# A change to a kernel

A Trainium2 kernel in raw Bass. Each change is traced through the code before it is run; then its result is given, and at the end why.

## The inputs

From the reference program:

~~~python
D_MODEL = 1024
BATCH = 1
SEQ = 256
DEPTH = 2
CTX_LEN = 256
GRID_W = 64
N_MOD = 6
CONV_DIM = 512
CONV_K = 31
MLA_HEADS = 8
Q_LORA = 384
KV_LORA = 256
QK_NOPE = 64
QK_ROPE = 32
V_HEAD = 64
QK_HEAD = QK_NOPE + QK_ROPE
AXIS_PAIRS = QK_ROPE // 4
ROPE_THETA = 10000.0
SOFTMAX_SCALE = 1.0 / math.sqrt(QK_HEAD)
Q_BLOCK = 128
GMLP_DIM = 512
GMLP_GROUPS = 8
GMLP_GROUP_DIM = GMLP_DIM // GMLP_GROUPS
CHUNK = 128
N_BRANCH = 3
COL_Q = 2 * CONV_DIM
COL_KV = COL_Q + Q_LORA
COL_KR = COL_KV + KV_LORA
COL_GM = COL_KR + QK_ROPE
COL_GATE = COL_GM + 2 * GMLP_DIM
IN_DIM = COL_GATE + N_BRANCH * D_MODEL
D_FF = 2816
N_EXPERTS = 8
TOP_K = 2
D_FF_EXPERT = 3584
MOE_BLOCK = 128
N_DENSE_LAYERS = (DEPTH + 1) // 2
N_MOE_LAYERS = DEPTH // 2
RMS_EPS = 1e-6
LN_EPS = 1e-5
kernel_name = "hybrid_conv_mla_gmlp_moe_dit"
~~~

The reference program's inputs, by name, type and shape:

~~~text
x: float32 [1, 256, 1024]
c: float32 [1, 1024]
ctx: float32 [1, 256, 1024]
c_ctx: float32 [1024]
w_mod: float32 [2, 1024, 6144]
b_mod: float32 [2, 6144]
norm_g: float32 [2, 4, 1024]
w_in: float32 [2, 1024, 5792]
b_gate: float32 [2, 3072]
conv_dw: float32 [2, 31, 512]
conv_db: float32 [2, 512]
conv_ln_g: float32 [2, 512]
conv_ln_b: float32 [2, 512]
w_conv_out: float32 [2, 512, 1024]
q_norm_g: float32 [2, 384]
w_uq: float32 [2, 384, 768]
kv_norm_g: float32 [2, 256]
w_ukv: float32 [2, 256, 1024]
w_attn_out: float32 [2, 512, 1024]
gmlp_ln_g: float32 [2, 512]
gmlp_ln_b: float32 [2, 512]
w_spatial: float32 [2, 8, 128, 128]
b_spatial: float32 [2, 8, 128]
w_gmlp_out: float32 [2, 512, 1024]
w_out: float32 [2, 1024, 1024]
ffn_w13: float32 [1, 1024, 5632]
ffn_w2: float32 [1, 2816, 1024]
router_w: float32 [1, 1024, 8]
moe_w13: float32 [1, 8, 1024, 7168]
moe_w2: float32 [1, 8, 3584, 1024]
~~~

## The kernel

This version passes the check below. Parts that the changes do not touch are left out, as marked.

~~~python
from contextlib import ExitStack
import numpy as np
import concourse.bass as bass
from concourse import mybir
F32 = mybir.dt.float32
F32R = mybir.dt.float32r
I32 = mybir.dt.int32
U32 = mybir.dt.uint32
ACT = mybir.ActivationFunctionType
ALU = mybir.AluOpType
AX = mybir.AxisListType
P = 128
D = 1024
KD = D // P
LAT = 256
TOK = 512
LAYERS = 2
HEADS = 8
QK_HEAD = 96
NOPE = 64
VH = 64
# ... lines 22 to 35 left out
TAPS_UNIT = (2, 3)
# ... lines 37 to 49 left out
HN = FFE // NB
# ... lines 51 to 69 left out
ESPLIT = 6
BLOCKS_MIN, BLOCKS_MAX = 4, 11
BLOCKS = BLOCKS_MAX + 1
VECS = 6
# ... lines 74 to 77 left out
MOD_COL = 256
def plan():
    chunks, accs = [], []
    for L in range(LAYERS):
        for t in ("kv0", "kv1", "kr", "q0", "q1", "q2"):
            chunks.append((t, L))
            accs.append((t, L))
        for i in range(4):
            for s in ("cg", "ca"):
                chunks.append((s, L, i))
                accs.append((s, L, i))
        chunks.append(("uk", L))
        accs += [("uk", L, j) for j in range(4)]
        chunks.append(("uv", L))
        accs += [("uv", L, t) for t in range(4)]
# ... lines 93 to 98 stand in the diff
                accs.append((s, L, i))
        for f in range(8):
            for key, fed in [(("gate", L, f, b), [("gate", L, f, b)]) for b in range(3)] + [
                    (("br", L, f), [("br", L, f, 0), ("br", L, f, 1)]), (("brg", L, f), [("br", L, f, 2)])]:
                chunks.append(key)
                accs += fed
        for f in range(8):
            chunks.append(("out", L, f))
            accs.append(("out", L, f))
# ... lines 108 to 122 left out
CHUNK, ACC, PART = plan()
# ... lines 124 to 130 left out
    def next(self, s, k=1):
        self.n[s] = self.n.get(s, 0) + k
        return self.n[s]
def build(nc, A, out):
    with ExitStack() as ctx:
        at = [16512]
        def place(name, shape, dt, where=None):
            size = 4 * int(np.prod(shape[1:]))
            if where is None:
                where = at[0]
                at[0] += (size + 31) // 32 * 32
            return nc.alloc_sbuf_tensor_at(name, shape, dt, offset=where)
        def sem(name):
            return ctx.enter_context(nc.semaphore(name))
        hres = place("hres", [P, KD, TOK], F32)
        par = [place(f"par{L}", [P, NPAR], F32) for L in range(LAYERS)]
        ident = place("ident", [P, P], F32)
        ones = place("ones", [P, P], F32)
        rope = place("rope", [P, LAT], F32)
# ... lines 150 to 153 left out
        rstd = place("rstd", [P, TOK], F32)
        rdiag = rstd[:, 0:2 * P].rearrange("p (t q) -> p t q", t=2)
        std_at = at[0]
        std = place("std", [P, TOK], F32)
        rcol = place("rcol", [P, 2], F32)
        fin_sq = place("fin_sq", [P, 2], F32)
        wsT_at = at[0]
        wsT = place("wsT", [P, 8, P], F32)
# ... lines 162 to 168 stand in the diff
        cs32 = place("cs32", [P, KD, 2], F32, at[0] + 1024)
        modrow = [place(f"modrow{i}", [P, 256], F32) for i in range(2)]
        base = at[0]
        raw = [place(f"raw{i}", [P, CH], F32) for i in range(RAW)]
        whi = [place(f"whi{i}", [P, CH], F32R) for i in range(SPLIT)]
        wlo = [place(f"wlo{i}", [P, CH], F32R) for i in range(SPLIT)]
        ah = place("ah", [P, KD, TOK], F32R)
# ... lines 176 to 180 left out
        oh = place("oh", [P, 4, TOK], F32R)
        ol = place("ol", [P, 4, TOK], F32R)
# ... lines 183 to 186 left out
        cnh = place("cnh", [P, 5, TOK], F32R)
        cnl = place("cnl", [P, 5, TOK], F32R)
# ... lines 189 to 193 left out
        UPW = 4 * 2 * (LAT + 2 * PAD) * 4
        up = place("up", [P, 4, 2, LAT + 2 * PAD], F32, w0)
        w1 = w0 + (UPW + 31) // 32 * 32
        mod_a = [place(f"mod_a{i}", [P, CH], F32, w) for i, w in enumerate((u0, u0 + 4096, w1 + 37888))]
        c32 = place("c32", [P, 5, TOK], F32, w1)
        sq5 = place("sq5", [P, 5, TOK], F32, w1 + 10240)
        csig = place("csig", [P, 2, TOK], F32, w1 + 20480)
        krt = place("krt", [P, 2, TOK], F32, w1 + 24576)
        kT = place("kT", [QK_HEAD, HEADS, TOK], F32, w1)
        V = place("V", [P, 4, HEADS * VH], F32, w1 + 16384)
# ... lines 204 to 210 stand in the diff
        sq4 = place("sq4", [P, 4, TOK], F32, w1 + 24576)
        mh = place("mh", [P, KD, TOK], F32R, w0)
        ml = place("ml", [P, KD, TOK], F32R, w0 + 16384)
        gsig = place("gsig", [P, 3, TOK], F32, w1 + 32768)
        msum = place("msum", [P, 2, TOK], F32, gm0 + 16384)
        y16 = place("y16", [P, KD, TOK], F32, u0)
        ysq = place("ysq", [P, 2, TOK], F32, u0 + 16384)
# ... lines 218 to 246 left out
        before = [place(f"before{i}", [P, 16], F32) for i in range(2)]
# ... lines 248 to 267 left out
        def ftok(t, k, nk=1):
            return hres[:, k:k + nk, LAT + t * P:LAT + (t + 1) * P]
        ps = [ctx.enter_context(nc.psum_tensor(f"bank{i}", [P, 512], F32)) for i in range(8)]
        acc_bank = ps[0:2]
        STAT, MISC = ps[2], ps[3]
        sc_bank = ps[4:6]
        TB = ps[6]
        o_bank = (ps[7], ps[3])
        const_landed = sem("const_landed")
# ... lines 277 to 283 left out
        chunk_used = sem("chunk_used")
        part = sem("part")
        acc_free = [sem("acc_free0"), sem("acc_free1")]
# ... lines 287 to 302 left out
        rdiag_ready = sem("rdiag_ready")
        norm_t = sem("norm_t")
        x_hi = sem("x_hi")
        x_lo = sem("x_lo")
        sub_ready = sem("sub_ready")
        sig_ready = sem("sig_ready")
        sc_ready = sem("sc_ready")
# ... lines 310 to 320 stand in the diff
        sp_psum = sem("sp_psum")
        sp_done = sem("sp_done")
        res_ready = sem("res_ready")
        tap_done = [sem(f"tap_done{i}") for i in range(4)]
        conv_sum = sem("conv_sum")
        raw_e = [sem(f"raw_e{i}") for i in range(ERAW)]
        e_hi = sem("e_hi")
# ... lines 328 to 356 left out
        def p_(L, name, i=0, n=1):
            c = PCOL[name] + i
            return par[L][:, c:c + n]
        def streams(n):
            return [(0, LAT, 0)] + ([(LAT, TOK, 1)] if n == TOK else [])
        def live(L):
            return TOK if L < LAYERS - 1 else LAT
        def mod_bank(v):
            return (STAT if 2 <= v < VECS else sc_bank[v % 2])[:, 0:256]
        def column_bank(v):
# ... lines 367 to 372 stand in the diff
            a = ACC[key]
            eng.wait_ge(acc_free[a % 2], a // 2 + 1)
        n_const = 2
        block = ctx.enter_context(nc.Block())
        @block.sync
        def _(sp):
            sp.dma_start(cs32[:], A["cvec"]).then_inc(c_landed, 16)
            sp.dma_start(sel8[:], A["sel8"]).then_inc(c_landed, 16)
            sp.dma_start(hres[:], A["xT"]).then_inc(xt_landed, 16)
            sp.dma_start(ones[:], A["ones"]).then_inc(ones_landed, 16)
            for i in range(MOD_START):
                sp.dma_start(mod_s[i][:], A["mod"][i]).then_inc(mods_landed[i], 16)
                if i == KD:
                    for L in range(LAYERS):
                        sp.dma_start(par[L][:], A["par"][L]).then_inc(par_landed, 16)
            total = len(CHUNK)
            for c in range(total):
                if c >= RAW:
                    sp.wait_ge(w_lo, c - RAW + 1)
                sp.dma_start(raw[c % RAW][:], A["dense"][c]).then_inc(raw_landed[c % RAW], 16)
                if c == RAW - 1:
# ... lines 394 to 402 stand in the diff
            sp.dma_start(iota[:], A["iota"]).then_inc(const_landed, 16)
            sp.dma_start(U[:], A["upper"]).then_inc(const_landed, 16)
            sp.dma_start(rw[:], A["rw"]).then_inc(const_landed, 16)
            sp.wait_ge(niter_ready, 1)
            n_iter = sp.value_load(niter_i[0:1, 0:1], min_val=BLOCKS_MIN, max_val=BLOCKS_MAX)
            first = sp.value_load(ids_i[0:1, 0:1], min_val=0, max_val=EXPERTS - 1)
            def fetch(expert, c, place_):
                sp.dma_start(eraw[place_ % ERAW][:], A["moe"][bass.ds(expert, 1), c].rearrange("a p n -> (a p) n")
                             ).then_inc(raw_e[place_ % ERAW], 16)
            for i in range(EPRE + ERAW):
                if i >= ERAW:
                    sp.wait_ge(e_lo, i - ERAW + 1)
                fetch(first, stored(i + (EFIRST if i < EPRE else -EPRE)), i)
            with sp.Fori(0, n_iter) as it:
                this = sp.value_load(ids_i[0:1, bass.ds(it, 1)], min_val=0, max_val=EXPERTS - 1)
                following = sp.value_load(ids_i[0:1, bass.ds(it + 1, 1)], min_val=0, max_val=EXPERTS - 1)
                for c in range(EN):
                    sp.wait_ge(e_lo, it * EN + (EPRE + c + 1))
# ... lines 421 to 423 left out
            sp.wait_ge(e_lo, n_iter * EN + (EPRE + ERAW))
            for half in range(2):
                sp.wait_ge(fin_ready, KD // 2 * (half + 1))
                ks = slice(KD // 2 * half, KD // 2 * (half + 1))
                sp.dma_start(out[:, ks, :], hres[:, ks, 0:LAT]).then_inc(out_landed, 16)
            sp.wait_ge(out_landed, 32)
        @block.gpsimd
        def _(pool):
# ... lines 432 to 434 left out
            pool.wait_ge(chunk_used, CHUNK[("brg", 0, 7)] + 1)
            for i in range(VECS * KD):
                if i == MOD_B - 1:
                    pool.wait_ge(chunk_used, CHUNK[("out", 0, 0)] + 1)
# ... lines 439 to 442 left out
        def _(pe):
            n = Counts()
            def mm3(dst, wh, wl, xh, xl, first, last):
                pe.matmul(dst, wh, xh, start=first, stop=False, skip_group_check=True)
                pe.matmul(dst, wh, xl, start=False, stop=False, skip_group_check=True)
                return pe.matmul(dst, wl, xh, start=False, stop=last, skip_group_check=True)
            def weights(key):
                c = CHUNK[key]
                pe.wait_ge(w_lo, c + 1)
                return whi[c % SPLIT], wlo[c % SPLIT]
            def bank(key):
                a = ACC[key]
                if a >= 2:
                    pe.wait_ge(acc_free[a % 2], a // 2)
                return acc_bank[a % 2]
            def column_tile(key, xh, xl, nk, ntok, off=0, acc=None, wait_x=None, signal=chunk_used):
                wh, wl = weights(key)
                b = bank(acc or key)
                for k in range(nk):
                    if wait_x is not None:
                        pe.wait_ge(x_lo, wait_x[k])
                    cols = slice(off + k * P, off + (k + 1) * P)
# ... lines 465 to 507 left out
            for L in range(LAYERS):
# ... lines 509 to 518 left out
                else:
# ... lines 520 to 522 left out
                    for k in range(KD):
                        pe.wait_ge(sq_ready, n.next(sq_ready))
                        mm = pe.matmul(STAT[:], ones[:], t16[:, k, :], start=(k == 0), stop=(k == KD - 1),
                                       skip_group_check=True)
# ... lines 527 to 547 left out
                wh, wl = weights(("uk", L))
                for j in range(4):
                    b = bank(("uk", L, j))
                    for k in range(2):
                        cols = slice(k * 512 + j * P, k * 512 + (j + 1) * P)
                        mm = mm3(b[:], wh[:, cols], wl[:, cols], cnh[:, k, :], cnl[:, k, :], k == 0, k == 1)
                    mm.then_inc(chunk_used if j == 3 else part, 1)
                wh, wl = weights(("uv", L))
                for t in range(4):
                    b = bank(("uv", L, t))
                    ts = slice(t * P, (t + 1) * P)
                    for k in range(2):
                        mm = mm3(b[:], cnh[:, k, ts], cnl[:, k, ts], wh[:, k * 512:(k + 1) * 512],
                                 wl[:, k * 512:(k + 1) * 512], k == 0, k == 1)
                    mm.then_inc(chunk_used if t == 3 else part, 1)
# ... lines 563 to 594 stand in the diff
                    lo, hi = keys_of(t)
                    nk = (hi - lo) // P
                    pe.wait_ge(pt_ready, base_u + u + 1)
# ... lines 598 to 622 stand in the diff
                    column_tile(("gu", L, i), ah, al, KD, nq)
                    if i == 0:
                        stat_bank()
                        if L == 0:
                            pe.wait_ge(mod_taken, 2)
                        taken(pe, ("gv", L, 3))
                        for k in range(4):
                            mm = pe.matmul(STAT[:, 0:nq], ones[:], vT[:, k, 0:nq], start=(k == 0), stop=(k == 3))
# ... lines 631 to 648 left out
                for i in range(4):
                    if L or i >= 2:
                        pe.wait_ge(sp_done, 4 * L + i - 1)
# ... lines 652 to 670 left out
                for f in range(8):
# ... lines 672 to 674 left out
                    if f >= 1:
                        pe.wait_ge(sq_ready, n.next(sq_ready))
                        pe.matmul(STAT[:, 0:nq], ones[:], ysq[:, (f - 1) % 2, 0:nq], start=(f == 1), stop=False,
                                  skip_group_check=True).then_inc(ysq_used, 1)
                pe.wait_ge(sq_ready, n.next(sq_ready))
                pe.matmul(STAT[:, 0:nq], ones[:], ysq[:, 1, 0:nq], start=False, stop=True,
                          skip_group_check=True).then_inc(sumsq_psum, 1)
                n.next(sumsq_psum)
                if L == 0:
# ... lines 684 to 686 left out
                    for k in range(KD):
                        pe.wait_ge(sq_ready, n.next(sq_ready))
                        mm = pe.matmul(STAT[:], ones[:], t16[:, k, :], start=(k == 0), stop=(k == KD - 1),
                                       skip_group_check=True)
# ... lines 691 to 698 left out
                if L == 0:
# ... lines 700 to 702 left out
                    for g, ng in enumerate(FF_GROUPS):
# ... lines 704 to 712 left out
                        for f in range(8):
# ... lines 714 to 716 left out
                            if g == 2 and f >= 1:
                                pe.wait_ge(sq_ready, n.next(sq_ready))
                                pe.matmul(STAT[:], ones[:], fh[:, (f - 1) % 2, :], start=(f == 1), stop=False,
                                          skip_group_check=True).then_inc(ysq_used, 1)
                        k0 += ng
                    pe.wait_ge(sq_ready, n.next(sq_ready))
                    pe.matmul(STAT[:], ones[:], fh[:, 1, :], start=False, stop=True,
                              skip_group_check=True).then_inc(sumsq_psum, 1)
# ... lines 725 to 745 left out
            pe.matmul(STAT[:, 16:24], ones[:], mask[:, 1, :], start=False, stop=True,
                      skip_group_check=True).then_inc(rank_psum, 1)
# ... lines 748 to 827 left out
            for pair in range(4):
                for i in range(2):
                    k = 2 * pair + i
                    for t in range(2):
                        mm = pe.matmul(ps[4 + pair][:, i * LAT + t * P:i * LAT + (t + 1) * P],
                                       macc[:, t, k * P:(k + 1) * P], rdiag[:, t, :], start=True, stop=True,
                                       skip_group_check=True)
                mm.then_inc(mt_psum, 1)
        @block.scalar
        def _(act):
# ... lines 838 to 847 left out
            def chain(ins):
                ins.then_inc(act_chain, 1)
                act.wait_ge(act_chain, n.next(act_chain))
            def await_acc(key, chunk=None):
# ... lines 852 to 854 left out
            def await_part(key, chunk):
# ... lines 856 to 858 left out
            def root(ntok, inv_n, which):
                act.wait_ge(sumsq_psum, n.next(sumsq_psum))
                nc.scalar.activation(std[:, 0:ntok], STAT[:, 0:ntok], ACT.Sqrt, bias=eps[:, which:which + 1],
                                     scale=inv_n).then_inc(std_ready, 1)
# ... lines 863 to 873 left out
            def copy_rows(v):
# ... lines 875 to 877 left out
                nc.scalar.copy(modrow[v % 2][:], mod_bank(v)).then_inc(mod_rows, 1)
# ... lines 879 to 881 left out
            for L in range(LAYERS):
# ... lines 883 to 899 left out
                def low_rank(t, name, ntok):
                    b, free = await_acc((name, L))
                    nc.scalar.copy(c32[:, t, 0:ntok], b[:, 0:ntok]).then_inc(free, 1)
                    act.wait_ge(free, ACC[(name, L)] // 2 + 1)
# ... lines 904 to 906 left out
                b, free = await_acc(("kr", L))
                nc.scalar.copy(krt[64:96, 0, LAT:TOK], b[64:96, LAT:TOK]).then_inc(sig_ready, 1)
                for t in range(3):
                    low_rank(2 + t, f"q{t}", nq)
                def low_norm(tiles, ntok, g_name):
                    for t in tiles:
                        act.wait_ge(norm_t, n.next(norm_t))
                        nc.scalar.copy(cnh[:, t, 0:ntok], sq5[:, t, 0:ntok]).then_inc(x_hi, 1)
                for i in range(4):
                    b, free = await_acc(("cg", L, i))
                    if i >= 2:
                        taken(act, ("ca", L, i - 2))
                    nc.scalar.activation(csig[:, i % 2, 0:nq], b[:, 0:nq], ACT.Sigmoid).then_inc(free, 1)
# ... lines 920 to 928 left out
                for j in range(4):
                    key = ("uk", L, j)
                    b, free = await_part(key, ("uk", L)) if j < 3 else await_acc(key, ("uk", L))
                    chain(nc.scalar.copy(kT[0:64, 2 * j, :], b[0:64, :]))
                    nc.scalar.copy(kT[0:64, 2 * j + 1, :], b[64:128, :]).then_inc(free, 1)
                taken(act, ("kr", L))
                chain(nc.scalar.copy(kT[64:96, :, :], krt[64:96, 0:1, :].broadcast_to([32, HEADS, TOK])))
                for t in range(4):
                    key = ("uv", L, t)
                    b, free = await_part(key, ("uv", L)) if t < 3 else await_acc(key, ("uv", L))
                    nc.scalar.copy(V[:, t, :], b[:]).then_inc(free, 1)
                units = UNITS[L]
# ... lines 941 to 958 stand in the diff
                        act.wait_ge(pt_psum, base_u + u + 1)
# ... lines 960 to 972 stand in the diff
                        if base_u + s >= 2:
                            act.wait_ge(pt_psum, base_u + s - 1)
# ... lines 975 to 986 stand in the diff
                for i in range(4):
                    b, free = await_acc(("gu", L, i))
                    nc.scalar.activation(uT[:, i, 0:nq], b[:, 0:nq], ACT.Gelu_apprx_tanh).then_inc(free, 1)
                    if i == 0:
                        for k in range(4):
                            act.wait_ge(sub_ready, n.next(sub_ready))
                            nc.scalar.activation(sq4[:, k, 0:nq], vT[:, k, 0:nq], ACT.Square).then_inc(sq_ready, 1)
                    if i == 1:
                        root(nq, 1.0 / CONV, 1)
                    if i == 2:
                        for k in range(4):
                            act.wait_ge(norm_t, n.next(norm_t))
                            nc.scalar.activation(vT[:, k, 0:nq], vT[:, k, 0:nq], ACT.Identity,
                                                 bias=p_(L, "gmlp_ln_b", k),
                                                 scale=p_(L, "gmlp_ln_g", k)).then_inc(vt_ready, 1)
                round_to(CHUNK[("gu", L, 3)] + 2)
                for c in range(nq // P):
                    act.wait_ge(vt_psum, n.next(vt_psum))
                    nc.scalar.copy(vtok[:, c, :], TB[:]).then_inc(vtok_ready, 1)
# ... lines 1006 to 1008 left out
                for i in range(4):
                    act.wait_ge(sp_done, 4 * L + i + 1)
                    nc.scalar.copy(gmh[:, i, 0:nq], uT[:, i, 0:nq]).then_inc(x_hi, 1)
                for f in range(8):
                    for b_ in range(3):
                        b, free = await_acc(("gate", L, f, b_))
                        nc.scalar.activation(gsig[:, b_, 0:nq], b[:, 0:nq], ACT.Sigmoid,
                                             bias=p_(L, "b_gate", 8 * b_ + f)).then_inc(free, 1)
                        if (f, b_) == (0, 0):
                            root(nq, 1.0 / CONV, 1)
                        if (f, b_) == (0, 1):
                            for i in range(4):
                                act.wait_ge(norm_t, n.next(norm_t))
                                nc.scalar.activation(vT[:, i, 0:nq], cacc[:, i, 0:nq], ACT.Silu,
                                                     bias=p_(L, "conv_ln_b", i),
                                                     scale=p_(L, "conv_ln_g", i)).then_inc(vt_ready, 1)
                                act.wait_ge(vt_ready, 8 * L + 4 + i + 1)
                                nc.scalar.copy(uch[:, i, 0:nq], vT[:, i, 0:nq]).then_inc(x_hi, 1)
                    round_to(CHUNK[("brg", L, f)] + 2)
                    act.wait_ge(norm_t, n.next(norm_t))
                    nc.scalar.copy(mh[:, f, 0:nq], msum[:, f % 2, 0:nq]).then_inc(x_hi, 1)
                for f in range(8):
                    b, free = await_acc(("out", L, f))
                    nc.scalar.copy(y16[:, f, 0:nq], b[:, 0:nq]).then_inc(free, 1)
                    act.wait_ge(free, ACC[("out", L, f)] // 2 + 1)
# ... lines 1034 to 1042 left out
                if L == 0:
# ... lines 1044 to 1047 left out
                    for g, ng in enumerate(FF_GROUPS):
                        for i in range(ng):
                            k = k0 + i
                            b, free = await_acc(("fa", k))
# ... lines 1052 to 1059 left out
                        for f in range(8):
                            b, free = await_acc(("f2", g, f))
# ... lines 1062 to 1141 left out
        def _(dve):
# ... lines 1143 to 1152 left out
            def chain(ins):
                ins.then_inc(dve_chain, 1)
                dve.wait_ge(dve_chain, n.next(dve_chain))
# ... lines 1156 to 1198 left out
            def taps(count):
                for _ in range(count):
                    if not taps_left:
                        return
                    L, i, t = min(taps_left[:2], key=lambda x: (x[2], x[1]))
                    taps_left.remove([L, i, t])
                    if t + 1 < TAPS:
                        taps_left.insert(0, [L, i, t + 1])
                    ns = live(L) // LAT
                    src = up[:, i, 0:ns, t:t + LAT]
                    acc = cacc[:, i, 0:ns * LAT].rearrange("p (s t) -> p s t", s=ns)
                    w = p_(L, "conv_dw", TAPS * i + t)
                    if t == 0:
                        ins = dve.tensor_scalar(acc, src, w, p_(L, "conv_db", i), ALU.mult, ALU.add)
                    else:
                        dve.wait_ge(tap_done[i], (TAPS - 1) * L + t)
                        ins = dve.scalar_tensor_tensor(acc, src, w, acc, ALU.mult, ALU.add)
                    ins.then_inc(tap_done[i] if t < TAPS - 1 else conv_sum, 1)
            def modulation(L, lo, hi):
                dve.wait_ge(modcol_done, VECS * L + hi // 8)
                cols = column_bank(VECS * L + lo // 8)[:, MOD_COL:MOD_COL + 96].rearrange("p (m s) -> p s m", s=2)
# ... lines 1220 to 1224 left out
                for s in range(2):
                    for w in range(2):
                        scale, gate = slice(24 * w + 8, 24 * w + 16), slice(24 * w + 16, 24 * w + 24)
# ... lines 1228 to 1236 left out
            for L in range(LAYERS):
# ... lines 1238 to 1250 left out
                b, free = await_acc(("kr", L))
                if L == 0:
                    dve.wait_ge(const_landed, 16 * n_const)
                dve.wait_ge(sig_ready, n.next(sig_ready))
                chain(dve.tensor_tensor(krt[64:96, 1, 0:LAT], b[96:128, 0:LAT], rope[96:128, :], ALU.mult))
                chain(dve.tensor_tensor(krt[64:96, 0, 0:LAT], b[64:96, 0:LAT], rope[64:96, :], ALU.mult))
                dve.tensor_tensor(krt[64:96, 0, 0:LAT], krt[64:96, 0, 0:LAT], krt[64:96, 1, 0:LAT],
                                  ALU.add).then_inc(free, 1)
                for t in range(3):
                    rest_to(CHUNK[(f"q{t}", L)] + 2)
                def low_norm(tiles, ntok, name):
                    invert(ntok)
                    for i, t in enumerate(tiles):
                        dve.scalar_tensor_tensor(sq5[:, t, 0:ntok], c32[:, t, 0:ntok], p_(L, name, i),
                                                 rstd[:, 0:ntok], ALU.mult, ALU.mult).then_inc(norm_t, 1)
# ... lines 1266 to 1268 left out
                for i in range(4):
                    rest_to(CHUNK[("cg", L, i)] + 2)
                    b, free = await_acc(("ca", L, i))
                    taken(dve, ("cg", L, i))
                    ns = nq // LAT
                    dve.tensor_tensor(up[:, i, 0:ns, PAD:PAD + LAT],
                                      b[:, 0:nq].rearrange("p (s t) -> p s t", s=ns),
                                      csig[:, i % 2, 0:nq].rearrange("p (s t) -> p s t", s=ns),
                                      ALU.mult).then_inc(free, 1)
                    taken(dve, ("ca", L, i))
                    taps_left.append([L, i, 0])
                    taps(TAPS_CA[i])
                    if i == 1:
                        low_norm((0, 1), TOK, "kv_norm_g")
                    if i == 2:
                        low_norm((2, 3, 4), nq, "q_norm_g")
                rest_to(CHUNK[("uk", L)] + 2)
# ... lines 1286 to 1311 stand in the diff
                        dve.wait_ge(sc_ready, base_u + s + 1)
# ... lines 1313 to 1327 stand in the diff
                    rest_to(CHUNK[("gv", L, i)] + 2)
                    taps(TAPS_GV)
                def centre(x):
                    chain(dve.tensor_scalar(rstd[:, 0:nq], STAT[:, 0:nq], 1.0 / CONV, None, ALU.mult))
                    for i in range(4):
                        dve.tensor_tensor(x[:, i, 0:nq], x[:, i, 0:nq], rstd[:, 0:nq], ALU.subtract).then_inc(sub_ready, 1)
                    dve.wait_ge(sub_ready, n.next(sub_ready, 4))
                rest_to(CHUNK[("gu", L, 0)] + 2)
                taps(TAPS_GV)
                dve.wait_ge(mean_psum, 2 * L + 1)
                centre(vT)
                rest_to(CHUNK[("gu", L, 1)] + 2)
                taps(TAPS_GV)
                invert(nq)
                for i in range(4):
                    dve.tensor_tensor(vT[:, i, 0:nq], vT[:, i, 0:nq], rstd[:, 0:nq], ALU.mult).then_inc(norm_t, 1)
# ... lines 1344 to 1350 left out
                for i in range(4):
# ... lines 1352 to 1357 left out
                    dve.tensor_tensor(uT[:, i, 0:nq], uT[:, i, 0:nq], msum[:, i % 2, 0:nq], ALU.mult).then_inc(sp_done, 1)
                    dve.wait_ge(sp_done, 4 * L + i + 1)
# ... lines 1360 to 1362 left out
                for i in range(4):
                    dve.tensor_tensor(cacc[:, i, 0:nq], cacc[:, i, 0:nq], rstd[:, 0:nq], ALU.mult).then_inc(norm_t, 1)
# ... lines 1365 to 1367 left out
                for f in range(8):
# ... lines 1369 to 1371 left out
                    for b_ in range(3):
                        key = ("br", L, f, b_)
                        b, free = (await_part(key, ("br", L, f)) if b_ == 0 else
                                   await_acc(key, (("br", L, f) if b_ == 1 else ("brg", L, f))))
                        if b_ == 0:
                            for gb in range(3):
                                taken(dve, ("gate", L, f, gb))
                            dve.tensor_tensor(m0, b[:, 0:nq], gsig[:, 0, 0:nq], ALU.mult).then_inc(free, 1)
                        else:
                            dve.tensor_tensor(gsig[:, b_, 0:nq], b[:, 0:nq], gsig[:, b_, 0:nq],
                                              ALU.mult).then_inc(free, 1)
                        dve.wait_ge(free, ACC[key] // 2 + 1)
                    chain(dve.tensor_tensor(m0, m0, gsig[:, 1, 0:nq], ALU.add))
                    dve.tensor_tensor(m0, m0, gsig[:, 2, 0:nq], ALU.add).then_inc(norm_t, 1)
# ... lines 1386 to 1391 left out
                if L == 0:
# ... lines 1393 to 1395 left out
                    for g, ng in enumerate(FF_GROUPS):
                        for i in range(ng):
                            k = k0 + i
                            rest_to(CHUNK[("fa", k)] + 2)
                            b, free = await_acc(("fg", k))
# ... lines 1401 to 1404 left out
                        for f in range(8):
                            b, free = await_acc(("f2", g, f))
# ... lines 1407 to 1563 left out
    kind, L = key[0], key[1]
# ... lines 1565 to 1645 left out
~~~

## The check

Each version is built for the chip and then run in the instruction-level simulator with its race detector on. The run must end, and the outputs must be finite and agree with the reference within bounds. A version can fail by a data race, a semaphore race, a deadlock, NaN or inf, wrong values, a read of memory that it has not written, or a refusal by the build. The simulator fills memory that was never written with NaN and refuses most reads of bytes that still belong to an earlier tile.

## Change 1, to the kernel above

~~~diff
--- before.py
+++ after.py
@@ -93,6 +93,9 @@
         for j in range(4):
             chunks.append(("uq", L, j))
             accs += [("uq", L, j, h) for h in range(2)]
+            if j > L:
+                accs.append(("ot", L, j - 1 - L))
+        accs += [("ot", L, j) for j in range(3 - L, 4)]
         for s in ("gv", "gu"):
             for i in range(4):
                 chunks.append((s, L, i))
@@ -162,7 +165,7 @@
         bsp = place("bsp", [P, 4, P], F32)
         negmax = place("negmax", [P, 2], F32)
         rsum = place("rsum", [P, 2], F32)
-        rinv = place("rinv", [P, 2], F32)
+        rinv = place("rinv", [P, 4], F32)
         rowmax = place("rowmax", [P, 2], F32)
         moe_base = at[0]
         cst = place("cst", [P, KD, 32], F32)
@@ -204,7 +207,8 @@
         qT = place("qT", [QK_HEAD, 2, TOK], F32, w1 + 24576)
         pr = place("pr", [P, 2, TOK], F32, w1 + 28672)
         pT = place("pT", [P, 2, TOK], F32, w1 + 32768)
-        diag = place("diag", [P, 2, P], F32, w1 + 36864)
+        qT2 = place("qT2", [QK_HEAD, 2, TOK], F32, wsT_at)
+        otok = place("otok", [P, 4, P], F32, std_at)
         uT = place("uT", [P, 4, TOK], F32, w1)
         vT = place("vT", [P, 4, TOK], F32, w1 + 8192)
         vtok = place("vtok", [P, 4, CONV], F32, w1 + 16384)
@@ -310,11 +314,11 @@
         negmax_ready = sem("negmax_ready")
         exp_ready = sem("exp_ready")
         rinv_ready = sem("rinv_ready")
-        p_ready = sem("p_ready")
         pt_psum = sem("pt_psum")
         pt_ready = sem("pt_ready")
         o_psum = sem("o_psum")
         o_ready = sem("o_ready")
+        ot_psum = sem("ot_psum")
         vt_ready = sem("vt_ready")
         vt_psum = sem("vt_psum")
         vtok_ready = sem("vtok_ready")
@@ -367,6 +371,18 @@
             return STAT if 2 <= v < VECS else MISC
         UNITS = {L: [(j, h, t) for j in range(4) for h in range(2) for t in range(live(L) // P)]
                  for L in range(LAYERS)}
+        def pair_units(L):
+            return len(UNITS[L]) // 4
+        def query_pair(L, s):
+            j, r = divmod(s + 3, pair_units(L))
+            if s == 0:
+                return 0
+            return j if r == 0 and 1 <= j < 4 else None
+        def output_pair(L, s):
+            j, r = divmod(s - 3, pair_units(L))
+            return j - 1 if r == 0 and 1 <= j <= 4 else None
+        def qT_of(j):
+            return qT2 if j % 2 else qT
         def keys_of(t):
             return (0, TOK) if t < 2 else (LAT, TOK)
         def taken(eng, key):
@@ -394,9 +410,8 @@
                     sp.dma_start(ident[:], A["ident"]).then_inc(const_landed, 16)
                     sp.dma_start(rope[:], A["rope"]).then_inc(const_landed, 16)
                 for L in range(LAYERS):
-                    if c == CHUNK[("q0", L)]:
-                        if L:
-                            sp.wait_ge(sp_done, 4 * L)
+                    if c == CHUNK[("gv", L, 2)]:
+                        sp.wait_ge(sc_ready, sum(len(UNITS[i]) for i in range(L + 1)))
                         sp.dma_start(wsT[:], A["wsT"][L]).then_inc(layer_landed, 16)
                         sp.dma_start(bsp[:], A["bsp"][L]).then_inc(layer_landed, 16)
             sp.wait_ge(chunk_used, total)
@@ -563,32 +578,33 @@
                 xl_seen += 5
                 pe.wait_ge(x_lo, xl_seen)
                 units = UNITS[L]
+                def queries(j):
+                    wh, wl = weights(("uq", L, j))
+                    for hh_ in range(2):
+                        b = bank(("uq", L, j, hh_))
+                        for k in range(3):
+                            cols = slice((k * 2 + hh_) * P, (k * 2 + hh_ + 1) * P)
+                            mm = mm3(b[:, 0:nq], wh[:, cols], wl[:, cols], cnh[:, 2 + k, 0:nq],
+                                     cnl[:, 2 + k, 0:nq], k == 0, k == 2)
+                        mm.then_inc(chunk_used if hh_ else part, 1)
                 def scores(u):
                     j, h, t = units[u]
                     if (h, t) == (0, 0):
-                        wh, wl = weights(("uq", L, j))
-                        for hh_ in range(2):
-                            b = bank(("uq", L, j, hh_))
-                            for k in range(3):
-                                cols = slice((k * 2 + hh_) * P, (k * 2 + hh_ + 1) * P)
-                                mm = mm3(b[:, 0:nq], wh[:, cols], wl[:, cols], cnh[:, 2 + k, 0:nq],
-                                         cnl[:, 2 + k, 0:nq], k == 0, k == 2)
-                            mm.then_inc(chunk_used if hh_ else part, 1)
                         taken(pe, ("uv", L, 3))
+                        taken(pe, ("uq", L, j, 0))
                         taken(pe, ("uq", L, j, 1))
                     if base_u + u >= 2:
                         pe.wait_ge(exp_ready, base_u + u - 1)
                     lo, hi = keys_of(t)
-                    pe.matmul(sc_bank[u % 2][:, 0:hi - lo], qT[:, h, t * P:(t + 1) * P],
+                    pe.matmul(sc_bank[u % 2][:, 0:hi - lo], qT_of(j)[:, h, t * P:(t + 1) * P],
                               kT[:, 2 * j + h, lo:hi], start=True, stop=True).then_inc(sc_ready, 1)
                 def turn(u):
                     lo, hi = keys_of(units[u][2])
-                    pe.wait_ge(p_ready, base_u + u + 1)
+                    pe.wait_ge(exp_ready, base_u + u + 1)
                     if base_u + u:
                         pe.wait_ge(pt_ready, base_u + u)
                     for i in range((hi - lo) // P):
-                        mm = pe.matmul(TB[:, i * P:(i + 1) * P], pr[:, u % 2, i * P:(i + 1) * P], diag[:, u % 2, :],
-                                       start=True, stop=True, skip_group_check=True)
+                        mm = pe.transpose(TB[:, i * P:(i + 1) * P], pr[:, u % 2, i * P:(i + 1) * P], ident[:])
                     mm.then_inc(pt_psum, 1)
                 def values(u):
                     j, h, t = units[u]
@@ -598,25 +614,37 @@
                     if base_u + u >= 2:
                         pe.wait_ge(o_ready, base_u + u - 1)
                     for i in range(nk):
-                        mm = pe.matmul(o_bank[u % 2][64 * h:64 * h + 64, 0:P],
+                        mm = pe.matmul(o_bank[u % 2][:, 0:VH], pT[:, u % 2, i * P:(i + 1) * P],
                                        V[:, lo // P + i, (2 * j + h) * VH:(2 * j + h + 1) * VH],
-                                       pT[:, u % 2, i * P:(i + 1) * P], start=(i == 0), stop=(i == nk - 1))
+                                       start=(i == 0), stop=(i == nk - 1))
                     mm.then_inc(o_psum, 1)
+                def outputs(j):
+                    pe.wait_ge(o_ready, base_u + (j + 1) * pair_units(L))
+                    b = bank(("ot", L, j))
+                    for t in range(nq // P):
+                        mm = pe.transpose(b[:, t * P:(t + 1) * P], otok[:, t, :], ident[:])
+                    mm.then_inc(ot_psum, 1)
                 base_u = 0 if L == 0 else len(UNITS[0])
                 stat_bank()
-                for s in range(len(units) + 3):
+                if L == 0:
+                    pe.wait_ge(const_landed, 16 * n_const)
+                for s in range(len(units) + 4):
+                    if s == 0:
+                        queries(0)
                     if s < len(units):
                         scores(s)
                     if 2 <= s <= len(units) + 1:
                         turn(s - 2)
-                    if s >= 3:
+                    if output_pair(L, s) is not None:
+                        outputs(output_pair(L, s))
+                    if 3 <= s <= len(units) + 2:
                         values(s - 3)
-                    if L == 0 and s >= KD and s % KD == 0:
+                    if s and query_pair(L, s) is not None:
+                        queries(query_pair(L, s))
+                    if L == 0 and s >= KD and s % KD == 0 and s <= len(units):
                         turn_rows(1 + s // KD)
                     if L == 0 and s < (VECS - 2) * KD:
                         mod_chunk()
-                if L == 0:
-                    pe.wait_ge(const_landed, 16 * n_const)
                 for i in range(4):
                     column_tile(("gv", L, i), ah, al, KD, nq)
                 for i in range(4):
@@ -941,18 +969,18 @@
                 base_u = 0 if L == 0 else len(UNITS[0])
                 if L == 0:
                     act.wait_ge(const_landed, 16 * n_const)
-                for s in range(len(units) + 3):
-                    if L == 0 and s >= KD and s % KD == 0:
+                def take_queries(j):
+                    for hh_ in range(2):
+                        key = ("uq", L, j, hh_)
+                        b, free = (await_acc if hh_ else await_part)(key, ("uq", L, j))
+                        if nq == TOK:
+                            nc.scalar.copy(qT_of(j)[64:96, hh_, LAT:TOK], b[64:96, LAT:TOK])
+                        nc.scalar.copy(qT_of(j)[0:64, hh_, 0:nq], b[0:64, 0:nq]).then_inc(sig_ready, 1)
+                for s in range(len(units) + 4):
+                    if L == 0 and s >= KD and s % KD == 0 and s <= len(units):
                         copy_rows(1 + s // KD)
-                    if s < len(units):
-                        j, h, t = units[s]
-                        if (h, t) == (0, 0):
-                            for hh_ in range(2):
-                                key = ("uq", L, j, hh_)
-                                b, free = (await_acc if hh_ else await_part)(key, ("uq", L, j))
-                                if nq == TOK:
-                                    nc.scalar.copy(qT[64:96, hh_, LAT:TOK], b[64:96, LAT:TOK])
-                                nc.scalar.copy(qT[0:64, hh_, 0:nq], b[0:64, 0:nq]).then_inc(sig_ready, 1)
+                    if s == 0:
+                        take_queries(0)
                     if 2 <= s <= len(units) + 1:
                         u = s - 2
                         lo, hi = keys_of(units[u][2])
@@ -960,13 +988,6 @@
                         if base_u + u >= 2:
                             act.wait_ge(o_psum, base_u + u - 1)
                         nc.scalar.copy(pT[:, u % 2, 0:hi - lo], TB[:, 0:hi - lo]).then_inc(pt_ready, 1)
-                    if 1 <= s <= len(units):
-                        u = s - 1
-                        act.wait_ge(rinv_ready, base_u + u + 1)
-                        if base_u + u >= 2:
-                            act.wait_ge(pt_psum, base_u + u - 1)
-                        nc.scalar.activation(diag[:, u % 2, :], ident[:], ACT.Copy,
-                                             scale=rinv[:, u % 2:u % 2 + 1]).then_inc(p_ready, 1)
                     if s < len(units):
                         lo, hi = keys_of(units[s][2])
                         act.wait_ge(negmax_ready, base_u + s + 1)
@@ -975,12 +996,21 @@
                         nc.scalar.activation(pr[:, s % 2, 0:hi - lo], sc_bank[s % 2][:, 0:hi - lo], ACT.Exp,
                                              bias=negmax[:, s % 2:s % 2 + 1], scale=SCALE,
                                              accum_out=rsum[:, s % 2:s % 2 + 1]).then_inc(exp_ready, 1)
-                    if s >= 3:
+                    out_j = output_pair(L, s)
+                    if out_j is not None:
+                        act.wait_ge(ot_psum, 4 * L + out_j + 1)
+                    if 3 <= s <= len(units) + 2:
                         u = s - 3
                         j, h, t = units[u]
+                        act.wait_ge(rinv_ready, base_u + u + 1)
                         act.wait_ge(o_psum, base_u + u + 1)
-                        nc.scalar.copy(oh[64 * h:64 * h + 64, j, t * P:(t + 1) * P],
-                                       o_bank[u % 2][64 * h:64 * h + 64, 0:P]).then_inc(x_hi, 1)
+                        nc.scalar.activation(otok[:, t, 64 * h:64 * h + 64], o_bank[u % 2][:, 0:VH], ACT.Copy,
+                                             scale=rinv[:, u % 4:u % 4 + 1]).then_inc(o_ready, 1)
+                    if out_j is not None:
+                        b = acc_bank[ACC[("ot", L, out_j)] % 2]
+                        nc.scalar.copy(oh[:, out_j, 0:nq], b[:, 0:nq]).then_inc(x_hi, 1)
+                    if s and query_pair(L, s) is not None:
+                        take_queries(query_pair(L, s))
                 for i in range(4):
                     b, free = await_acc(("gv", L, i))
                     nc.scalar.activation(vT[:, i, 0:nq], b[:, 0:nq], ACT.Gelu_apprx_tanh).then_inc(free, 1)
@@ -1286,26 +1316,19 @@
                 rest_to(CHUNK[("uv", L)] + 2)
                 units = UNITS[L]
                 base_u = 0 if L == 0 else len(UNITS[0])
+                def turn_queries(j):
+                    for hh_ in range(2):
+                        key = ("uq", L, j, hh_)
+                        b, free = (await_acc if hh_ else await_part)(key, ("uq", L, j))
+                        dve.wait_ge(sig_ready, n.next(sig_ready))
+                        chain(dve.tensor_tensor(rstd[64:96, 0:LAT], b[96:128, 0:LAT], rope[96:128, :], ALU.mult))
+                        chain(dve.tensor_tensor(rstd[64:96, LAT:TOK], b[64:96, 0:LAT], rope[64:96, :], ALU.mult))
+                        dve.tensor_tensor(qT_of(j)[64:96, hh_, 0:LAT], rstd[64:96, 0:LAT], rstd[64:96, LAT:TOK],
+                                          ALU.add).then_inc(free, 1)
+                        taken(dve, key)
                 for s in range(len(units) + 4):
-                    if s < len(units):
-                        j, h, t = units[s]
-                        if (h, t) == (0, 0):
-                            for hh_ in range(2):
-                                key = ("uq", L, j, hh_)
-                                b, free = (await_acc if hh_ else await_part)(key, ("uq", L, j))
-                                dve.wait_ge(sig_ready, n.next(sig_ready))
-                                chain(dve.tensor_tensor(rstd[64:96, 0:LAT], b[96:128, 0:LAT], rope[96:128, :], ALU.mult))
-                                chain(dve.tensor_tensor(rstd[64:96, LAT:TOK], b[64:96, 0:LAT], rope[64:96, :], ALU.mult))
-                                dve.tensor_tensor(qT[64:96, hh_, 0:LAT], rstd[64:96, 0:LAT], rstd[64:96, LAT:TOK],
-                                                  ALU.add).then_inc(free, 1)
-                                taken(dve, key)
-                    if 1 <= s <= len(units):
-                        u = s - 1
-                        i = u % 2
-                        dve.wait_ge(exp_ready, base_u + u + 1)
-                        if base_u + u >= 2:
-                            dve.wait_ge(p_ready, base_u + u - 1)
-                        dve.reciprocal(rinv[:, i:i + 1], rsum[:, i:i + 1]).then_inc(rinv_ready, 1)
+                    if s == 0:
+                        turn_queries(0)
                     if s < len(units):
                         lo, hi = keys_of(units[s][2])
                         i = s % 2
@@ -1313,15 +1336,21 @@
                         chain(dve.tensor_reduce(rowmax[:, i:i + 1], sc_bank[i][:, 0:hi - lo], AX.X, ALU.max))
                         dve.tensor_scalar(negmax[:, i:i + 1], rowmax[:, i:i + 1], -SCALE, None,
                                           ALU.mult).then_inc(negmax_ready, 1)
-                    if s >= 4:
-                        u = s - 4
-                        j, h, t = units[u]
+                    if 1 <= s <= len(units):
+                        u = s - 1
+                        dve.wait_ge(exp_ready, base_u + u + 1)
+                        if base_u + u >= 4:
+                            dve.wait_ge(o_ready, base_u + u - 3)
+                        dve.reciprocal(rinv[:, u % 4:u % 4 + 1], rsum[:, u % 2:u % 2 + 1]).then_inc(rinv_ready, 1)
+                    taps(TAPS_UNIT[L])
+                    out_j = output_pair(L, s)
+                    if out_j is not None:
                         dve.wait_ge(x_hi, n.next(x_hi))
-                        rows = slice(64 * h, 64 * h + 64)
-                        dve.tensor_tensor(ol[rows, j, t * P:(t + 1) * P], o_bank[u % 2][rows, 0:P],
-                                          oh[rows, j, t * P:(t + 1) * P].bitcast(F32),
-                                          ALU.subtract).then_inc(o_ready, 1)
-                    taps(TAPS_UNIT[L])
+                        a = ACC[("ot", L, out_j)]
+                        dve.tensor_tensor(ol[:, out_j, 0:nq], acc_bank[a % 2][:, 0:nq],
+                                          oh[:, out_j, 0:nq].bitcast(F32), ALU.subtract).then_inc(acc_free[a % 2], 1)
+                    if s and query_pair(L, s) is not None:
+                        turn_queries(query_pair(L, s))
                 if L == 0:
                     modulation(0, 16, 48)
                 for i in range(4):
~~~

### Trace

**Step 1. Hunks in order.**
- `plan()`: adds `("ot", L, j)` accumulator entries.
- `rinv`: [P,2] to [P,4].
- `diag` goes; `qT2` is laid over `wsT`, `otok` over `std`.
- Semaphore `p_ready` goes; `ot_psum` arrives.
- Helpers `pair_units`, `query_pair`, `output_pair`, `qT_of`.
- sync: the `wsT`/`bsp` load moves from chunk q0 to gv2, behind `sc_ready`.
- PE: `queries` hoisted; `turn` is a transpose by `ident`; `values` gives [query, 64]; `outputs` transposes `otok` into an acc bank.
- ACT: `take_queries` hoisted; diag step gone; scale by `rinv` into `otok`; `oh` copied once per pair.
- DVE: `turn_queries` hoisted; reciprocal after negmax; `ol` once per pair, incrementing `acc_free`.

**Step 2. Sizes.** `qT2` takes 2·512·4 = 4096 bytes, and `wsT` 8·128·4 = 4096. `otok` takes 4·128·4 = 2048, as does `std`. `rinv` at 16 bytes still pads to 32. Nothing moves.

**Step 3. Does the acc order match issue order?**
- L=0 has 32 units, `pair_units` 8. `query_pair`: s=0→0, 5→1, 13→2, 21→3. `output_pair`: 11→0, 19→1, 27→2, 35→3; the loop ends at s=35. PE order: uq0, uq1, ot0, uq2, ot1, uq3, ot2, ot3. The plan gives ot at `j > L` with index j-1, then `range(3,4)`: identical.
- L=1 has 16 units, `pair_units` 4. Queries: s=0, 1, 5, 9; outputs: 7, 11, 15, 19. PE order: uq0, uq1, uq2, ot0, uq3, ot1, ot2, ot3. The plan gives ot0 after uq2, ot1 after uq3, then ot2, ot3: identical.
- Negative s-3 leaves remainders 5, 6, 7 or 1, 2, 3, never 0.

Each ot increments `acc_free[a % 2]` once, so `a // 2` counts hold. How `PART` is formed from the lists is left out.

**Step 4. PE operands.** `turn`: `pr` [128 queries, 128 keys] times `ident` gives [keys, queries] in `TB`, F32 throughout. `values`: pT.T @ V is [128 queries, 64], F32 in PSUM columns 0:64. `outputs`: `otok[:, t, :]` is [token, 128 features] and becomes [feature, token], matching the old `oh` layout where head h sat at rows 64h. The denominator 1/rsum belongs to a query, now the partition, so a [P,1] scale is right. `ident` is covered by the `const_landed` wait now before the loop. That wait cannot hang: those loads follow chunk RAW-1, and the later `const_landed` loads come after `chunk_used` reaches `total`.

**Step 5. Removed `p_ready` and early `rinv_ready` waits: who protects `rsum` and `negmax`?** Exp s writes `rsum[s % 2]`, last read by reciprocal s-2. DVE issues that at step s-1, before negmax s. Exp s waits `negmax_ready, base_u + s + 1`. VectorE is strict FIFO, and the negmax chain also waits on the DVE before its signal. So the read precedes.

`negmax[s % 2]` is rewritten at step s; step s-1 had waited `exp_ready` for unit s-2. Closed. `pr[s % 2]` is held by the kept `pt_psum, base_u + s - 1` wait.

**Step 6. `rinv` ring.** DVE writes slot u%4 after `o_ready >= base_u+u-3`, which is unit u-4 consumed. At DVE step s that is unit s-5, consumed in ACT step s-2: no cycle. ACT waits `rinv_ready, base_u+u+1` before reading. For L=1, u=0: `o_ready >= 29`, already passed.

**Step 7. `otok` reuse.** At s=11, ACT would write unit 8 over `otok[:,0,0:64]`. It first waits `ot_psum, 1`. PE's `outputs(0)` waits `o_ready >= 8`, and unit 7 was consumed in ACT step 10. `outputs` stands before `values(8)`, which ACT needs next. `turn(9)` before it needs exp 9 and `pt_ready` of unit 8, both ACT steps ≤10. No cycle.

Does `std` still have a reader? `low_norm` on DVE, its last reader, precedes attention, and ACT's first `otok` write follows `negmax_ready`. The next `root` on ACT comes after the final `ot_psum` wait.

**Step 8. `oh`, `ol`.** ACT copies the bank after `ot_psum`, increments `x_hi`; DVE takes one `n.next(x_hi)` per pair, four on each side per layer. DVE reads the same bank only afterwards, so there is no ACT/DVE collision, and then frees it. The later PE reader of `oh`/`ol` has its wait left out, and `o_ready` no longer covers `ol`. But PE issues `gv` first: gv1 sits two accs after ot3 and `bank` waits for ot3's free. That orders both writes before the branch matmuls.

**Step 9. `qT`/`qT2` overwrite.** L=0: j=2 writes `qT` at s=13; scores of j=0 ended with unit 7, and both writers have since followed `sc_ready` (ACT through negmax). j=3 writes `qT2` at s=21; j=1 ended at unit 15. L=1: `qT` at s=5 after unit 3, `qT2` at s=9 after unit 7. Scores wait for both uq frees, which follow `sig_ready`, so ACT and DVE halves are written. The unsignalled first ACT copy precedes the signalled one on a strict FIFO engine.

**Step 10. `wsT` load.** It waits `sc_ready` 32, then 48, so the last `qT2` read is complete. Does sync block needed work? Raw chunk gv2 is issued before the wait; the scores need no later chunk. In L=1, `qT2` is written after L=0's spatial matmuls, since ACT has waited `sp_done` for all four. The same chain covers the dropped `sp_done` wait for `bsp`. The `layer_landed` waiter is left out; `wsT` and `bsp` are used in the spatial stage after gv and gu.

**Step 11. Cycles around hoisted queries.** L=1, s=1: PE issues scores(1), then `queries(1)`; ACT does exp 1, then takes; DVE does negmax 1, reciprocal 0, then turns. All agree. Bank for uq1,0 waits for uq0,0, freed in step 0. At s=5 in L=0 the same order holds. `o_bank` reuse waits `o_ready` of unit u-2 from ACT step s-2.

L=0 row turns remain at s=8, 16, 24, 32, as before, because of `s <= len(units)`. Chunk order uq0..uq3, gv is kept on all engines.

**Step 12. Forecast.** No fault was found. The riskiest new access is `otok` overwritten by the next pair while PE transposes it; `act.wait_ge(ot_psum, 4 * L + out_j + 1)` closes it. Next is `wsT` over `qT2`, closed by the `sc_ready` wait. The remaining doubt lies in left-out `PART`, `layer_landed` and aliasing lines. The version is expected to pass.

Verdict before the run: it passes the check (chance of passing: 83 in 100).

### Result

The version passed the check. It also gave the right result on a Trainium2 chip.

## Why change 1 passed

A near version deadlocked:

~~~text
DeadlockException: Deadlock detected!
simulate(): machine quiescent with 28 timeline(s) still parked — deadlock:
  core 0 I-10777: parked on SemWait { wait: SyncWait { sync_type: semaphore, id: 111, ant_name: Some("chunk_used"), wait_mode: sem_ge_imm, wait_value: Some(163), wait_reg: None }, receive_overhead_ns: 8 }
  core 0 I-13435: parked on SemWait { wait: SyncWait { sync_type: semaphore, id: 111, ant_name: Some("chunk_used"), wait_mode: sem_ge_imm, wait_value: Some(163), wait_reg: None }, receive_overhead_ns: 11 }
[cut]
~~~

From that version to this one:

~~~diff
--- before.py
+++ after.py
@@ -94,7 +94,7 @@
             chunks.append(("uq", L, j))
             accs += [("uq", L, j, h) for h in range(2)]
-            if j:
-                accs.append(("ot", L, j - 1))
-        accs.append(("ot", L, 3))
+            if j > L:
+                accs.append(("ot", L, j - 1 - L))
+        accs += [("ot", L, j) for j in range(3 - L, 4)]
         for s in ("gv", "gu"):
             for i in range(4):
~~~

The easiest place to break was the accumulator numbering. `bank` waits by position in the list that `plan()` builds, so that list must follow PE's issue order. In layer 1 `pair_units` is 4: uq2 is issued at s=5, ot0 at s=7, uq3 at s=9 and ot1 at s=11. `if j > L:` with `j - 1 - L`, and the tail `range(3 - L, 4)`, give exactly that order.

The near version listed ot0 before uq2 in both layers. Counting layer 1's uq0 from a, ot0 became a+4 and uq2's halves a+5 and a+6. At s=5 the second half waits in `pe.wait_ge(acc_free[a % 2], a // 2)` for ot0 to be freed, but the same PE stream issues ot0 only at s=7.

So uq2 never makes its `chunk_used` increment. The message's wait for 163 fits uq2 as chunk 162, a count that takes 68 feed-forward chunks from left-out lines. The two parked instructions are likely ACT and DVE in `await_acc`. Layer 0's list is the same in both versions. The rule comes from the code.

The trace in hindsight. The forecast was right. Step 3 decided it: it ran `query_pair` and `output_pair` for both layers and matched the list to PE's order, the point where the near version deadlocks. One reason in step 11 is false: `s <= len(units)` is not what keeps the row turns at s=8, 16, 24 and 32, since the loop ends at s=35 and no other multiple of 8 from 8 up occurs in it; the listed steps are right. Step 12 ranks `otok` reuse and `wsT` over `qT2` as riskiest; both are closed by the waits it names, though the near run tripped on the order of step 3. The pass settles, for the simulator, the doubts over `PART`, `layer_landed` and aliasing, and the chip gave the right result. Left-out lines carried parts of step 7 (the readers of `std`), step 8 (the wait before reading `oh` and `ol`) and step 10 (where `wsT` and `bsp` are used).

To carry over. When a new user joins a rotating pair of accumulator banks whose waits come from a position in a list, write out the issue order for each layer with its own loop lengths and compare it with the list; an order right for one layer can deadlock another.
